# A change to a kernel

A Trainium2 kernel in Tile for eight cores. Each change is traced through the code before it is run; then its result is given, and at the end why.

## The inputs

From the reference program:

~~~python
D_MODEL = 1024
BATCH = 1
SEQ = 512
DEPTH = 2
N_MIXERS = 2
N_A_LAYERS = (DEPTH + 1) // 2
N_B_LAYERS = DEPTH // 2
CONV_KERNEL = 31
POOL_WINDOWS = (2, 4, 8, 16)
N_POOL_GROUPS = len(POOL_WINDOWS)
POOL_GROUP_DIM = D_MODEL // N_POOL_GROUPS
D_FF = ((8 * D_MODEL // 3 + 127) // 128) * 128
FFN_CONV_KERNEL = 3
RMS_EPS = 1e-6
LN_EPS = 1e-5
kernel_name = "hybrid_conformerconv_msnpool_convffn"
_drawn_inputs = setup_float32
def setup_float32(seed: int = 0) -> dict:
    key = jax.random.key(0)
    ks = jax.random.split(key, 24)
    f32 = jnp.float32
    D, G, Cg = D_MODEL, N_POOL_GROUPS, POOL_GROUP_DIM
    nrm = lambda k, shape, sc: jax.random.normal(k, shape, f32) * sc
    gain = lambda k, shape: 1.0 + 0.05 * jax.random.normal(k, shape, f32)
    return {
        "x": jax.random.normal(ks[0], (BATCH, SEQ, D), f32),
        "norm_mix": gain(ks[1], (DEPTH, D)),
        "norm_ffn": gain(ks[2], (DEPTH, D)),
        "conv_w_pw1": nrm(ks[3], (N_A_LAYERS, D, 2 * D), D ** -0.5),
        "conv_b_pw1": nrm(ks[4], (N_A_LAYERS, 2 * D), 0.02),
        "conv_w_dw": nrm(ks[5], (N_A_LAYERS, CONV_KERNEL, D), CONV_KERNEL ** -0.5),
        "conv_b_dw": nrm(ks[6], (N_A_LAYERS, D), 0.02),
        "conv_ln_g": gain(ks[7], (N_A_LAYERS, D)),
        "conv_ln_b": nrm(ks[8], (N_A_LAYERS, D), 0.02),
        "conv_w_pw2": nrm(ks[9], (N_A_LAYERS, D, D), D ** -0.5),
        "conv_b_pw2": nrm(ks[10], (N_A_LAYERS, D), 0.02),
        "pool_w": nrm(ks[11], (N_B_LAYERS, G, Cg, Cg), Cg ** -0.5),
        "pool_b": nrm(ks[12], (N_B_LAYERS, D), 0.02),
        "pool_scale": gain(ks[13], (N_B_LAYERS, D)),
        "ffn_w_up": nrm(ks[14], (DEPTH, D, 2 * D_FF), D ** -0.5),
        "ffn_w_dw": nrm(ks[15], (DEPTH, FFN_CONV_KERNEL, D_FF), FFN_CONV_KERNEL ** -0.5),
        "ffn_b_dw": nrm(ks[16], (DEPTH, D_FF), 0.02),
        "ffn_w_down": nrm(ks[17], (DEPTH, D_FF, D), D_FF ** -0.5),
        "final_norm": gain(ks[18], (D,)),
    }
def setup_float32(seed=0):
    import zlib
    import numpy as np
    out = dict(_drawn_inputs(seed))
    spreads = {}
    factors = {'conv_b_pw1': 4.253,
     'conv_ln_b': 5.035,
     'conv_b_pw2': 3.193,
     'pool_b': 4.289,
     'ffn_b_dw': 4.644}
    for name, (base, spread) in spreads.items():
        noise = np.random.default_rng([zlib.crc32(name.encode()), seed]).standard_normal(out[name].shape)
        drawn = base * np.exp(spread * noise) if base else spread * noise
        out[name] = __import__('jax').numpy.asarray(drawn.astype(out[name].dtype))
    for name, factor in factors.items():
        out[name] = (out[name] * factor).astype(out[name].dtype)
    return out
def setup_inputs():
    return {k: jnp.asarray(v).astype(jnp.bfloat16) for k, v in setup_float32(0).items()}
~~~

## The kernel

This version passes the check below.

~~~python
from concourse import mybir
import concourse.bass as bass
import ml_dtypes
import numpy as np
BF = mybir.dt.bfloat16
F32 = mybir.dt.float32
I32 = mybir.dt.int32
ALU = mybir.AluOpType
ACT = mybir.ActivationFunctionType
NCH = 2
D = 1024
S = 512
P = 128
KT = 8
FFC = 352
MT = [(0, 128), (128, 128), (256, 96)]
TW = S // NCH
TS = TW // 8
HALO = 16
RMS_EPS = 1e-6
LN_EPS = 1e-5
WINS = (2, 4, 8, 16)
ALL = ("core_a", "core_b", "hbm")
def input_shard_spec():
    return {
        "conv_w_dw": (None, None, ALL),
        "conv_b_dw": (None, ALL),
        "ffn_w_dw": (None, None, ALL),
        "ffn_b_dw": (None, ALL),
        "ffn_w_down": (None, ALL, None),
    }
def kernel(tc, ins, outs):
    nc = tc.nc
    out = outs[0]
    x = ins["x"]
    TT, TSC, STT = nc.vector.tensor_tensor, nc.vector.tensor_scalar, nc.vector.scalar_tensor_tensor
    MM = nc.tensor.matmul
    with (
        tc.manual_schedule(),
        tc.sbuf_pool(name="w", bufs=1) as wp,
        tc.sbuf_pool(name="a", bufs=1) as ap_,
        tc.sbuf_pool(name="t", bufs=2) as tp,
        tc.psum_pool(name="pu", bufs=3) as pu,
        tc.psum_pool(name="pd", bufs=2) as pd,
        tc.psum_pool(name="pc", bufs=1) as pc,
    ):
        NX = S // P
        xt = [wp.tile([P, D], BF, name=f"xt{j}") for j in range(NX)]
        for j in range(2):
            nc.sync.dma_start(out=xt[j][:], in_=x[0, j * P:(j + 1) * P, :])
        pa = wp.tile([P, P], BF, name="pa")
        nc.vector.memset(pa[:], 0.0)
        nc.scalar.dma_start(out=pa[0:16, :], in_=ins["norm_mix"].rearrange("l (k p) -> (l k) p", p=P))
        nc.scalar.dma_start(out=pa[16:47, :], in_=ins["conv_w_dw"][0])
        nc.scalar.dma_start(out=pa[47:48, :], in_=ins["conv_b_dw"][0:1, :])
        ident = wp.tile([P, P], BF, name="ident")
        nc.gpsimd.memset(ident[:], 1.0)
        nc.gpsimd.affine_select(out=ident[:], in_=ident[:], compare_op=ALU.is_equal, fill=0.0, base=0,
                                pattern=[[-1, P]], channel_multiplier=1)
        ones = wp.tile([P, P], BF, name="ones")
        nc.vector.memset(ones[:], 1.0 / D)
        half = wp.tile([P, P], F32, name="half")
        nc.vector.memset(half[:], 0.5)
        pb = wp.tile([P, P], BF, name="pb")
        nc.vector.memset(pb[:], 0.0)
        tiny = wp.tile([P, 1], F32, name="tiny")
        nc.vector.memset(tiny[:], 0.0)
        nc.scalar.activation(tiny[:], tiny[:], ACT.Tanh)
        eps = {}
        for e in (RMS_EPS, LN_EPS):
            b = np.float32(8 * e).astype(ml_dtypes.bfloat16)
            if float(b) > 8 * e:
                b = np.nextafter(b, ml_dtypes.bfloat16(0))
            a = np.nextafter(b, ml_dtypes.bfloat16(1))
            n = int(round(P * (8 * e - float(b)) / (float(a) - float(b))))
            t = wp.tile([P, 64], BF, name=f"eps{len(eps)}")
            nc.gpsimd.memset(t[:], float(b))
            if n:
                nc.gpsimd.memset(t[0:n, :], float(a))
            eps[e] = t
        pid = nc.partition_id()
        SYNC = mybir.DependencyInfo(mybir.DependencyClass.Sync, mybir.DependencyReason.DATA)
        w1 = wp.tile([P, KT, 2, P], BF, name="w1")
        for h in (1, 0):
            nc.sync.dma_start(
                out=w1[:, :, h, :],
                in_=ins["conv_w_pw1"][0, :, bass.ds(pid * P + h * D, P)].rearrange("(k p) e -> p k e", p=P))
        for j in range(2, NX):
            nc.sync.dma_start(out=xt[j][:], in_=x[0, j * P:(j + 1) * P, :])
        nc.sync.dma_start(out=pb[0:2, :], in_=ins["conv_b_pw1"][0].rearrange("(h e) -> h e", h=2)[:, bass.ds(pid * P, P)])
        r8 = lambda n: ins[n].rearrange("l (k p) -> (l k) p", p=P)
        for i, n in enumerate(["conv_ln_g", "conv_ln_b"]):
            nc.scalar.dma_start(out=pb[8 + 8 * i:16 + 8 * i, :], in_=r8(n))
        nc.scalar.dma_start(out=pb[24:40, :], in_=r8("norm_ffn"))
        fw = ins["ffn_w_dw"]
        fb = ins["ffn_b_dw"]
        for m, (m0, mw) in enumerate(MT):
            nc.scalar.dma_start(out=pb[64 + 8 * m:70 + 8 * m, 0:mw], in_=fw[:, :, m0:m0 + mw].rearrange("l t f -> (l t) f"))
            nc.scalar.dma_start(out=pb[70 + 8 * m:72 + 8 * m, 0:mw], in_=fb[:, m0:m0 + mw])
        for i, n in enumerate(["conv_b_pw2", "pool_b", "pool_scale"]):
            nc.scalar.dma_start(out=pb[40 + 8 * i:48 + 8 * i, :], in_=r8(n))
        w2 = wp.tile([P, KT, D], BF, name="w2")
        wup = [wp.tile([P, KT, 2, FFC], BF, name="wup0"), w2[:, :, 0:2 * FFC].rearrange("p k (h f) -> p k h f", h=2)]
        wdn = [wp.tile([P, 3, D], BF, name=f"wdn{l}") for l in range(2)]
        pw = wp.tile([P, 4, 2, 256], BF, name="pw")
        npw = wp.tile([P, 4, 2, 256], BF, name="npw")
        plsb = wp.tile([P, D], BF, name="plsb")
        gfb = wp.tile([P, 256], BF, name="gfb")
        queue = []
        def big(out_, in_):
            d = nc.sync.dma_start(out=out_, in_=in_)
            if len(queue) >= 2:
                tc.add_manual_dep(d.ins, queue[-2].ins.name, SYNC, reason="two weight loads in flight")
            queue.append(d)
        def load_w2():
            for i in range(4):
                big(w2[:, 2 * i:2 * i + 2, :], ins["conv_w_pw2"][0, 256 * i:256 * (i + 1), :].rearrange("(k p) e -> p k e", p=P))
        def load_up(l):
            for i in range(2):
                for h in range(2):
                    big(wup[l][:, 4 * i:4 * i + 4, h, :],
                        ins["ffn_w_up"][l, 512 * i:512 * (i + 1), bass.ds(pid * FFC + h * 2816, FFC)].rearrange("(k p) f -> p k f", p=P))
        def load_dn(l):
            big(wdn[l][:, 0:2, :], ins["ffn_w_down"][l, 0:256, :].rearrange("(k p) e -> p k e", p=P))
            big(wdn[l][0:96, 2, :], ins["ffn_w_down"][l, 256:352, :])
        def load_pool():
            big(pw[:], ins["pool_w"][0].rearrange("g (k p) e -> p g k e", p=P))
            big(plsb[:], ins["pool_scale"][0:1, :].partition_broadcast(P))
            for q in range(4):
                big(gfb[q * TS:(q + 1) * TS, :], ins["final_norm"][q * 256:(q + 1) * 256].unsqueeze(0).partition_broadcast(TS))
        load_w2()
        load_up(0)
        load_dn(0)
        load_pool()
        AB = [pc.tile([P, 512], F32, name=f"A{c}") for c in range(NCH)]
        def params(src, name):
            ps = pd.tile([P, P], BF, name="dn")
            nc.tensor.transpose(ps[:], src[:], ident[:])
            o = wp.tile([P, P], F32, name=name)
            nc.vector.tensor_copy(o[:], ps[:])
            return o
        prA = params(pa, "prA")
        gmix = [prA[:, 0:8], prA[:, 8:16]]
        wdw = prA[:, 16:47]
        bdw = prA[:, 47:48]
        diag = wp.tile([P, 31, P], BF, name="diag")
        def diags(k0, k1):
            nc.gpsimd.affine_select(out=diag[:, k0:k1, :], in_=wdw[:, k0:k1].unsqueeze(2).to_broadcast([P, k1 - k0, P]),
                                    compare_op=ALU.is_equal, fill=0.0, base=0,
                                    pattern=[[0, k1 - k0], [-1, P]], channel_multiplier=1)
        def bc(col, w):
            return col.unsqueeze(2).to_broadcast([P, KT, w])
        def bk(row, w, k=KT):
            return row.unsqueeze(1).to_broadcast([P, k, w])
        def sums(c, w):
            return AB[c][:, 0:KT * w].rearrange("p (k t) -> p k t", k=KT)
        MS = pc.tile([P, 8, 64], F32, name="ms")
        slots = []
        def stat(w):
            slots.append(w)
            return MS[:, len(slots) % 8, 0:w]
        def meansq(sq, w, e=None):
            ps = stat(w)
            if e:
                MM(ps, ones[:], eps[e][:, 0:w], start=True, stop=False)
            for k in range(KT):
                MM(ps, ones[:], sq[:, k, :], start=(k == 0 and not e), stop=(k == KT - 1))
            return ps
        def rsqrt(v, w):
            y = tp.tile([P, w], F32, name="ry")
            a = tp.tile([P, w], F32, name="ra")
            b = tp.tile([P, w], F32, name="rb")
            yield TSC(y[:].bitcast(I32), v.bitcast(I32), -0.5, float(0x5F3759DF), ALU.mult, ALU.add)
            yield TT(a[:], y[:], y[:], ALU.mult)
            yield TT(a[:], a[:], v, ALU.mult)
            yield TSC(b[:], a[:], 0.375, -1.25, ALU.mult, ALU.add)
            yield TT(b[:], b[:], a[:], ALU.mult)
            yield STT(y[:], b[:], 1.875, y[:], ALU.add, ALU.mult)
            return y
        def drain(gen):
            while True:
                try:
                    next(gen)
                except StopIteration as e:
                    return e.value
        XT = [ap_.tile([P, KT, TW], BF, name=f"XT{c}") for c in range(NCH)]
        ss = [wp.tile([P, 2], F32, name=f"ss{c}") for c in range(NCH)]
        sqd = wp.tile([P, D], BF, name="sqd")
        def xpose(c):
            for i in range(2):
                j = 2 * c + i
                ps = pd.tile([P, KT, P], BF, name="dn")
                for k in range(KT):
                    nc.tensor.transpose(ps[:, k, :], xt[j][:, k * P:(k + 1) * P], ident[:])
                nc.scalar.activation(sqd[:], xt[j][:], ACT.Square, scale=1.0 / 32, accum_out=ss[c][:, i:i + 1])
                nc.vector.tensor_copy(XT[c][:, :, i * P:(i + 1) * P], ps[:])
                yield 0.9, 0
            TSC(ss[c][:], ss[c][:], RMS_EPS, None, ALU.add)
        def rhalf(c, rs):
            dr = tp.tile([P, 2, P], F32, name="dr")
            ps = pd.tile([P, TW], F32, name="dn")[:]
            for i in range(2):
                TSC(dr[:, i, :], ident[:], rs[:, i:i + 1], None, ALU.mult)
            for i in range(2):
                MM(ps[:, i * P:(i + 1) * P], half[:], dr[:, i, :], start=True, stop=True)
            return ps
        diags(0, 8)
        xpg = xpose(0)
        for _ in xpg:
            pass
        steps = rsqrt(ss[0][:], 2)
        rs0 = None
        for k in range(KT):
            if k < 4:
                nc.gpsimd.tensor_scalar(w1[:, k + 4, 1, :], w1[:, k + 4, 1, :], gmix[0][:, k + 4:k + 5], None, ALU.mult)
                TSC(w1[:, k, 1, :], w1[:, k, 1, :], gmix[0][:, k:k + 1], None, ALU.mult)
            if rs0 is None:
                try:
                    next(steps)
                except StopIteration as e:
                    rs0 = e.value
        for k in range(KT):
            TSC(w1[:, k, 0, :], w1[:, k, 0, :], gmix[0][:, k:k + 1], None, ALU.mult)
        for k0 in (8, 16, 24):
            diags(k0, min(k0 + 8, 31))
        ub = ap_.tile([P, 30 + S], BF, name="ub")
        nc.vector.memset(ub[:, 0:30], 0.0)
        prB = params(pb, "prB")
        lng, lnb = [prB[:, 8 + 8 * i:16 + 8 * i] for i in range(2)]
        gffn = [prB[:, 24:32], prB[:, 32:40]]
        fdw = [[[prB[:, 64 + 8 * m + 3 * l + t:65 + 8 * m + 3 * l + t] for t in range(3)] for m in range(3)] for l in range(2)]
        fdb = [[prB[:, 70 + 8 * m + l:71 + 8 * m + l] for m in range(3)] for l in range(2)]
        b2h = wp.tile([P, KT], BF, name="b2h")
        nc.vector.tensor_copy(b2h[:], prB[:, 40:48])
        sbf = wp.tile([P, KT], F32, name="sbf")
        TT(sbf[:], prB[:, 48:56], prB[:, 56:64], ALU.mult)
        sbh = wp.tile([P, KT], BF, name="sbh")
        nc.vector.tensor_copy(sbh[:], sbf[:])
        sbl = wp.tile([P, KT], BF, name="sbl")
        TT(sbl[:], sbf[:], sbh[:], ALU.subtract)
        b1h = wp.tile([P, 2], F32, name="b1h")
        TSC(b1h[:], prB[:, 0:2], 0.5, None, ALU.mult)
        ict = wp.tile([P, 4, 2, 2 * TS], F32, name="ict")
        for g, w in enumerate(WINS):
            nc.gpsimd.memset(ict[:, g, :, :], 1.0 / w)
            for t in range(w - 1):
                nc.gpsimd.memset(ict[:, g, :, t:t + 1], 1.0 / (t + 1))
        ic0 = ap_.tile([P, 4, 2, TS], F32, name="ic0")
        ics = [ic0[:], ict[:, :, :, TS:]]
        acts = [ap_.tile([P, 3, 2 + S], BF, name=f"act{l}") for l in range(2)]
        for l in range(2):
            nc.gpsimd.memset(acts[l][:, :, 0:2], 0.0)
        SND = [ap_.tile([P, 9, KT, TS], BF, name=f"snd{c}") for c in range(NCH)]
        nc.gpsimd.memset(SND[0][:, 0, :, :], 0.0)
        NPC = 2
        MPP = KT // NPC
        U = [ap_.tile([P, 8, TS], BF, name=f"U_{c}") for c in range(NCH)]
        H1 = [[ap_.tile([P, 8, KT, TS], BF, name=f"H1_{l}_{c}") for c in range(NCH)] for l in range(2)]
        RCV = [[[ap_.tile([P, 8, MPP, TS], BF, name=f"rcv{l}_{c}_{q}") for q in range(NPC)]
                for c in range(NCH)] for l in range(2)]
        RCH = [[ap_.tile([P, 8, MPP, HALO], BF, name=f"rch{c}_{q}") for q in range(NPC)] for c in range(NCH)]
        XH = [ap_.tile([P, 9, KT, HALO], BF, name=f"xh_{c}") for c in range(NCH)]
        Y = [ap_.tile([P, 8, 256], BF, name=f"Y_{c}") for c in range(NCH)]
        allb = [t[:] for t in U + XH + H1[0] + H1[1] + Y] + [t[:] for l in RCV for c in l for t in c] + [t[:] for c in RCH for t in c]
        nsem = NCH * (1 + 1 + 1 + 2 * NPC + 1 + NPC + 1)
        with tc.collective(replica_groups=[list(range(8))], shared_outs=allb, sems=nsem) as cc:
            sems = list(cc.sems)
            def send(dst, src, **kw):
                s = sems.pop()
                inc = cc.remote_dma_broadcast_einops(dst, src, remote_sem=s, **kw)
                cc.wait_inc(s, inc, acquire=[dst])
            def allgather(dst, h):
                send(dst[:].rearrange("p r k t -> p r (k t)"), h[:].rearrange("p k t -> p (k t)"), repeat="R p f -> S p R f")
            done = set()
            def until(flag):
                while flag not in done:
                    yield 0, 0.1
            xown = [ap_.tile([P, KT, TS], BF, name=f"xown{c}") for c in range(NCH)]
            hi = {(1, c): ap_.tile([P, KT, HALO + TS], BF, name=f"x1h{c}") for c in range(NCH)}
            lo = {}
            for c in range(NCH):
                for i in (2, 3):
                    hi[i, c] = ap_.tile([P, KT, TS], BF, name=f"x{i}h{c}")
                for i in (1, 2, 3):
                    lo[i, c] = ap_.tile([P, KT, TS], BF, name=f"x{i}l{c}")
            def split(i, c, src):
                h = hi[i, c][:, :, HALO:] if i == 1 else hi[i, c][:]
                nc.scalar.copy(h, src)
                TT(lo[i, c][:], src, h, ALU.subtract)
            def norm(c, src, w, gain, name):
                sq = tp.tile([P, KT, w], BF, name="sq")
                nc.scalar.activation(sq[:], src, ACT.Square)
                hg = tp.tile([P, KT, w], F32, name="hg")
                TT(hg[:], src, bc(gain, w), ALU.mult)
                yield 0, 0.5
                ps = meansq(sq, w, RMS_EPS)
                yield 0.3, 0.2
                y = drain(rsqrt(ps, w))
                h = tp.tile([P, KT, w], BF, name=name)
                TT(h[:], hg[:], bk(y[:], w), ALU.mult)
                yield 0, 1.7
                return h
            def conv_a(c):
                if c:
                    yield 0, 2.0
                    yield from xpose(c)
                    yield 0, 1.0
                    rs = drain(rsqrt(ss[c][:], 2))
                    yield 0, 1.0
                else:
                    rs = rs0
                sw = {}
                for h in (1, 0):
                    pp = pu.tile([P, TW], F32, name="up")[:]
                    for k in range(KT):
                        MM(pp, w1[:, k, h, :], XT[c][:, k, :], start=(k == 0), stop=(k == KT - 1))
                    if h:
                        rh = rhalf(c, rs)
                    sw[h] = tp.tile([P, TW], F32, name=f"sw{h}")
                    nc.scalar.copy(sw[h][:], pp)
                    TT(sw[h][:], sw[h][:], rh, ALU.mult)
                    if h:
                        th = tp.tile([P, TW], F32, name="th")
                        nc.scalar.activation(th[:], sw[1][:], ACT.Tanh, bias=b1h[:, 1:2])
                        nc.gpsimd.tensor_scalar(th[:], th[:], 1.0, None, ALU.add)
                    yield 1.05, 0
                o = c * TW
                STT(ub[:, 30 + o:30 + o + TW], sw[0][:], b1h[:, 0:1], th[:], ALU.add, ALU.mult)
                nc.gpsimd.tensor_copy(xown[c][:], XT[c][:, :, bass.ds(pid * TS, TS)])
                if c == 0:
                    nc.gpsimd.tensor_copy(ic0[:], ict[:, :, :, bass.ds((pid + 7) // 8 * TS, TS)])
                yield 0, 1.3
                pv = pu.tile([P, TW], F32, name="up")[:]
                for k in range(31):
                    MM(pv, diag[:, k, :], ub[:, o + k:o + k + TW], start=(k == 0), stop=(k == 30))
                    if k % 8 == 7:
                        yield 1.05, 0
                v = tp.tile([P, TW], BF, name="v")
                nc.scalar.activation(v[:], pv, ACT.Identity, bias=bdw)
                done.add(("conv", c))
                yield 0.9, 0.4
                send(U[c][:], v[:].rearrange("p (s t) -> p s t", s=8), rearrange="R p S t -> S p R t")
            def conv_b(c):
                yield 0, 1.3
                u = U[c]
                mean = meansq(u, TS)
                yield 0.25, 0.2
                dl = tp.tile([P, KT, TS], F32, name="dl")
                TT(dl[:], u[:], bk(mean, TS), ALU.subtract)
                po = sums(c, TS)
                MM(po, ident[:], xown[c][:], start=True, stop=False)
                MM(po, ident[:], bc(b2h[:], TS), start=False, stop=False)
                yield 0.35, 0.2
                sq = tp.tile([P, KT, TS], BF, name="sq")
                nc.scalar.activation(sq[:], dl[:], ACT.Square)
                TT(dl[:], dl[:], bc(lng, TS), ALU.mult)
                yield 0, 0.45
                ps = meansq(sq, TS, LN_EPS)
                yield 0.3, 0.2
                r = drain(rsqrt(ps, TS))
                TT(dl[:], dl[:], bk(r[:], TS), ALU.mult)
                TT(dl[:], dl[:], bc(lnb, TS), ALU.add)
                yield 0, 2.1
                vv = tp.tile([P, KT, TS], BF, name="vv")
                nc.scalar.activation(vv[:], dl[:], ACT.Silu)
                yield 0, 0.4
                for m in range(KT):
                    for k in range(KT):
                        MM(po[:, m, :], w2[:, k, m * P:(m + 1) * P], vv[:, k, :], start=False, stop=(m == KT - 1 and k == KT - 1))
                yield 1.75, 0.1
                h = yield from norm(c, po, TS, gffn[0], "h")
                allgather(H1[0][c], h)
                split(1, c, po)
                yield 0, 0.8
                send(XH[c][:, 1:9, :, :].rearrange("p r k t -> p r (k t)"), hi[1, c][:, :, TS:], repeat="R p k t -> S p R (k t)")
                if c == 0:
                    nc.gpsimd.memset(XH[c][:, 0, :, :], 0.0)
                else:
                    yield from until(("xh", 0))
                    nc.gpsimd.tensor_copy(XH[c][:, 0, :, :], XH[c - 1][:, 8, :, :])
                nc.gpsimd.tensor_copy(hi[1, c][:, :, 0:HALO], XH[c][:, bass.ds(pid, 1), :, :].squeeze(1))
                done.add(("xh", c))
                if c == NCH - 1:
                    load_up(1)
                    load_dn(1)
                yield 0, 1.4
            def fold_pool():
                yield 0, 27.0
                for k in range(2):
                    TT(pw[:, :, k, :], pw[:, :, k, :], plsb[:].rearrange("p (g e) -> p g e", g=4), ALU.mult)
                    yield 0, 2.0
                TSC(npw[:], pw[:], -1.0, None, ALU.mult)
            def ffn(l, c):
                if c:
                    yield from until(("up", l, c - 1))
                H = H1[l][c]
                act = acts[l]
                hid = tp.tile([P, 3, TW], BF, name="hid")
                o = 2 + c * TW
                def up(m, h):
                    m0, mw = MT[m]
                    pp = pu.tile([P, TW], F32, name="up")
                    for k in range(KT):
                        MM(pp[0:mw, :], wup[l][:, k, h, m0:m0 + mw], H[:, :, k, :], start=(k == 0), stop=(k == KT - 1))
                    return pp
                sgs = []
                for m, (m0, mw) in enumerate(MT):
                    pA = up(m, 0)
                    yield 1.05, 0
                    nc.scalar.activation(act[0:mw, m, o:o + TW], pA[0:mw, :], ACT.Identity)
                    t0 = tp.tile([P, TW], F32, name=f"t0{m}")
                    nc.scalar.activation(t0[0:mw, :], pA[0:mw, :], ACT.Identity, bias=fdb[l][m][0:mw], scale=fdw[l][m][2][0:mw])
                    STT(t0[0:mw, :], act[0:mw, m, o - 1:o - 1 + TW], fdw[l][m][1][0:mw], t0[0:mw, :], ALU.mult, ALU.add)
                    STT(t0[0:mw, :], act[0:mw, m, o - 2:o - 2 + TW], fdw[l][m][0][0:mw], t0[0:mw, :], ALU.mult, ALU.add)
                    sgs.append((t0, tp.tile([P, TW], F32, name=f"sg{m}")))
                for m, (m0, mw) in enumerate(MT):
                    t0, sg = sgs[m]
                    nc.scalar.activation(sg[0:mw, :], t0[0:mw, :], ACT.Silu)
                    pG = up(m, 1)
                    yield 1.05, 0
                    TT(hid[0:mw, m, :], pG[0:mw, :], sg[0:mw, :], ALU.mult)
                done.add(("up", l, c))
                if l and c == 0:
                    yield from until(("snd", 1))
                snd = SND[c]
                if l == 0 and c:
                    yield from until(("snd", 0))
                    nc.gpsimd.tensor_copy(snd[:, 0, :, HALO:], SND[c - 1][:, 8, :, HALO:])
                pq = {}
                def down(i, ks):
                    if i not in pq:
                        pq[i] = pd.tile([P, 2, TW], F32, name="dn") if i < 2 else pu.tile([P, 2, TW], F32, name="up")
                    for j in range(2):
                        for k in ks:
                            mw = MT[k][1]
                            MM(pq[i][:, j, :], wdn[l][0:mw, k, (2 * i + j) * P:(2 * i + j + 1) * P], hid[0:mw, k, :],
                               start=(k == 0 and j == 0), stop=(k == 2 and j == 1))
                for i in range(3):
                    down(i, (0, 1))
                    yield 0.55, 0
                for i in range(4):
                    down(i, (2,) if i < 3 else (0, 1, 2))
                    dst = snd[:, 1:9, 2 * i:2 * i + 2, :]
                    src = pq[i][:].rearrange("p m (s t) -> p s m t", s=8)
                    if i % 2 == 0:
                        nc.scalar.copy(dst, src)
                    else:
                        nc.scalar.copy(dst[:, :, 0, :], src[:, :, 0, :])
                        nc.vector.tensor_copy(dst[:, :, 1, :], src[:, :, 1, :])
                    yield (0.27, 0) if i < 3 else (0.8, 0)
                    if i % 2:
                        q = i // 2
                        ms = slice(q * MPP, (q + 1) * MPP)
                        if i == 3:
                            yield 0, 0.4
                        send(RCV[l][c][q][:], snd[:, 1:9, ms, :], rearrange="R p S m w -> S p R m w")
                        if l == 0:
                            sh = tp.tile([P, 8, MPP, HALO], BF, name="sh")
                            nc.gpsimd.tensor_copy(sh[:], snd[:, 0:8, ms, HALO:])
                            send(RCH[c][q][:], sh[:], rearrange="R p S m w -> S p R m w")
                if l == 0:
                    done.add(("snd", c))
            def reduce(l, c):
                W = TS + (HALO if l == 0 else 0)
                A = sums(c, W)
                i = 1 if l == 0 else 3
                MM(A, ident[:], hi[i, c][:], start=True, stop=False)
                MM(A[:, :, W - TS:], ident[:], lo[i, c][:], start=False, stop=False)
                yield 0.35, 1.2
                for q in range(NPC):
                    ks = slice(q * MPP, (q + 1) * MPP)
                    for r in range(8):
                        MM(A[:, ks, W - TS:], ident[:], RCV[l][c][q][:, r, :, :], start=False, stop=(l == 1 and q == NPC - 1 and r == 7))
                    yield 0.5, 0
                if l == 0:
                    for q in range(NPC):
                        ks = slice(q * MPP, (q + 1) * MPP)
                        for r in range(8):
                            MM(A[:, ks, 0:HALO], ident[:], RCH[c][q][:, r, :, :], start=False, stop=(q == NPC - 1 and r == 7))
                    yield 0.5, 0
                return A
            def pool_mix(c):
                yield from until(("xh", c))
                A = yield from reduce(0, c)
                hp = yield from norm(c, A, TS + HALO, gmix[1], "hp")
                split(2, c, A[:, :, HALO:])
                Sm = pu.tile([P, KT, TS], F32, name="up")[:]
                for g, w in enumerate(WINS):
                    for j in range(w):
                        MM(Sm[:, 2 * g:2 * g + 2, :], ident[:], hp[:, 2 * g:2 * g + 2, HALO - j:HALO - j + TS],
                           start=(g == 0 and j == 0), stop=(g == 3 and j == w - 1))
                pin = tp.tile([P, KT, TS], BF, name="pin")
                TT(pin[:].rearrange("p (g k) t -> p g k t", k=2), Sm.rearrange("p (g k) t -> p g k t", k=2), ics[c], ALU.mult)
                po = sums(c, TS)
                MM(po, ident[:], hi[2, c][:], start=True, stop=False)
                MM(po, ident[:], lo[2, c][:], start=False, stop=False)
                MM(po, ident[:], bc(sbh[:], TS), start=False, stop=False)
                MM(po, ident[:], bc(sbl[:], TS), start=False, stop=False)
                pwv = lambda t, m, k: t[:, m // 2, k, (m % 2) * P:(m % 2 + 1) * P]
                for m in range(KT):
                    for k in range(2):
                        MM(po[:, m, :], pwv(npw, m, k), hp[:, m // 2 * 2 + k, HALO:], start=False, stop=False)
                yield 1.9, 0.1
                for m in range(KT):
                    for k in range(2):
                        MM(po[:, m, :], pwv(pw, m, k), pin[:, m // 2 * 2 + k, :], start=False, stop=(m == KT - 1 and k == 1))
                yield 0.45, 0.1
                h = yield from norm(c, po, TS, gffn[1], "h")
                allgather(H1[1][c], h)
                split(3, c, po)
                yield 0, 2.1
            def final(c):
                A = yield from reduce(1, c)
                sq = tp.tile([P, KT, TS], BF, name="sq")
                nc.scalar.activation(sq[:], A, ACT.Square)
                xf = tp.tile([P, KT, TS], BF, name="xf")
                nc.vector.tensor_copy(xf[:], A)
                yield 0, 0.5
                ps = stat(1)
                MM(ps, ones[:], eps[RMS_EPS][:, 0:1], start=True, stop=False)
                for k in range(KT):
                    for q in range(4):
                        MM(ps[q * TS:(q + 1) * TS, :], sq[:, k, :], ones[:, 0:1], start=False, stop=(k == KT - 1))
                pt = pu.tile([P, 2, P], BF, name="up")
                for k in range(KT):
                    q = k // 2
                    nc.tensor.transpose(pt[q * TS:(q + 1) * TS, k % 2, :], xf[:, k, :], ident[:])
                yield 0.6, 0
                r = drain(rsqrt(ps, 1))
                yt = tp.tile([P, 256], BF, name="yt")
                STT(yt[:], pt[:].rearrange("t k p -> t (k p)"), r[:], gfb[:], ALU.mult, ALU.mult)
                yield 0, 1.6
                send(Y[c][:], yt[:], repeat="R t d -> S t R d")
                yield 0, 2.0
                for q in range(4):
                    eng = nc.sync if q % 2 == 0 else nc.scalar
                    eng.dma_start(
                        out=out[0, c * TW:(c + 1) * TW, q * 256:(q + 1) * 256].rearrange("(r t) d -> t r d", r=8),
                        in_=Y[c][q * TS:(q + 1) * TS, :, :])
            def chain(c):
                yield from conv_a(c)
                yield from conv_b(c)
                yield from ffn(0, c)
                yield from pool_mix(c)
                yield from ffn(1, c)
                yield from final(c)
            live = [[0.0, c, chain(c)] for c in range(NCH)] + [[0.0, NCH, fold_pool()]]
            t = 0.0
            while live:
                ready = [g for g in live if g[0] <= t + 1e-9]
                if not ready:
                    t = min(g[0] for g in live)
                    continue
                g = min(ready, key=lambda g: g[1])
                try:
                    cost, lat = next(g[2])
                    t += cost
                    g[0] = t + lat
                except StopIteration:
                    live.remove(g)
~~~

## The check

Each version is built for the chip and then run in the instruction-level simulator with its race detector on. The run must end, and the outputs must be finite and agree with the reference within bounds. A version can fail by a data race, a semaphore race, a deadlock, NaN or inf, wrong values, a read of memory that it has not written, or a refusal by the build. The simulator fills memory that was never written with NaN and refuses most reads of bytes that still belong to an earlier tile. Tile gives a tile its slot at its first write; tiles of one tag take their slots in the order in which the code first writes them, while other ready work may be reordered; a deadlock over slots is found when the kernel is built. The race detector takes semaphore waits and drains, with what follows from them, as order. Queue order serves between TensorE's matmuls and transposes, except in the row-tile case below; on another engine it does not order a compute instruction's write after an earlier compute instruction's read, whatever the distance. It also counts as data races, when nothing orders them, two engines on one PSUM bank and 32-partition quadrant, reads included; two matmuls from different row tiles of one tiling mode into one bank and quadrant; and two Pool instructions in which different Q7 cores both read or both write the same 16 partitions, the cores being counted from each operand's start partition. A wait on an engine's compute instruction covers its earlier compute instructions. Most reads of SBUF or PSUM bytes last written under another tensor's name are refused, padding included.

## Change 1, to the kernel above

~~~diff
--- before.py
+++ after.py
@@ -537,13 +537,14 @@
                     eng.dma_start(
                         out=out[0, c * TW:(c + 1) * TW, q * 256:(q + 1) * 256].rearrange("(r t) d -> t r d", r=8),
                         in_=Y[c][q * TS:(q + 1) * TS, :, :])
+            rank = {}
             def chain(c):
-                yield from conv_a(c)
-                yield from conv_b(c)
-                yield from ffn(0, c)
-                yield from pool_mix(c)
-                yield from ffn(1, c)
-                yield from final(c)
+                for i, stage in enumerate((conv_a(c), conv_b(c), ffn(0, c), pool_mix(c), ffn(1, c), final(c))):
+                    rank[c] = (i in (0, 2, 4), i, c)
+                    yield from stage
+            rank[NCH] = (True, 9, 0)
+            for c in range(NCH):
+                rank[c] = (True, 0, c)
             live = [[0.0, c, chain(c)] for c in range(NCH)] + [[0.0, NCH, fold_pool()]]
             t = 0.0
             while live:
@@ -551,7 +552,7 @@
                 if not ready:
                     t = min(g[0] for g in live)
                     continue
-                g = min(ready, key=lambda g: g[1])
+                g = min(ready, key=lambda g: rank[g[1]])
                 try:
                     cost, lat = next(g[2])
                     t += cost
~~~

### Trace

1. The diff has three parts.
 - `rank = {}` is added, and `chain(c)` now walks six stages and sets `rank[c] = (i in (0, 2, 4), i, c)` before each.
 - Start ranks are set: `rank[NCH] = (True, 9, 0)` for `fold_pool`, `(True, 0, c)` for the chains.
 - The pick becomes `key=lambda g: rank[g[1]]`. No instruction, shape, buffer or semaphore count changes. Only the order in which instructions are issued moves, under `tc.manual_schedule()`.

2. Names. `rank` holds keys 0, 1 and 2 before `live` is built, so the lookup cannot miss. The six stage calls only create generators, so nothing issues early. `False` sorts before `True`, so `conv_b`, `pool_mix` and `final` come first. Among `conv_a` and the two `ffn`s the earlier stage wins. `fold_pool` stays last, as before.

3. PSUM slots: can a third `dn` be wanted while `down` holds two? `down(0)` and `down(1)` hold both `pd` slots over yields. `ffn(0,1)` waits on `until(("snd", 0))`, and `ffn(1,0)` waits on `until(("snd", 1))`, so those pairs stay apart. `ffn(1,1)` starts only after `("up", 1, 0)`, and chain 0 then has the smaller rank with yields of latency 0 through its downs. `conv_b`, `pool_mix` and `final` take no `dn`. In `pu` each chain holds at most one tile over a yield (`pp`, `pv`, `pq[2]` or `pt`), so two of three slots. No shortage.

4. Shared buffers between chains. `ub`: both chains rank `(True, 0, c)` in `conv_a`, so chain 0 writes its columns before chain 1 convolves. `acts`, `SND` and `XH` are guarded by `until`. `wup[1]` overlays `w2`: `load_up(1)` issues at the end of `conv_b(1)`, behind `until(("xh", 0))`, which follows chain 0's reads of `w2`. The statistics in `MS` issue each group whole. Of these, `acts`, `SND`, `XH` and `wup[1]` close by the quoted flags.

5. `npw` and `pw` have no flag. `TSC(npw[:], pw[:], -1.0, None, ALU.mult)` is the only writer of `npw`, in the last step of `fold_pool`. The readers are `MM(po[:, m, :], pwv(npw, m, k), ...)` in `pool_mix`. Only the modelled clock puts one before the other. Question: does `fold_pool` still finish first? The loop is run by hand.

6. First trips.
 - Chain 0 takes 1.05 + 1.05 to t = 2.1, then sleeps to 3.4.
 - Chain 1 sleeps to 4.1. `fold_pool` takes its first `next` here and sleeps 27.0, to 29.1.
 - Chain 0 convolves to 7.45 and enters `conv_b` at 8.35.
 - Interleaving with `conv_a(1)`, chain 0 issues the `w2` matmuls at 15.9 to 17.65, finishes its norm to wake at 22.65, issues `XH` at 23.45 and wakes at 24.85.
 - Chain 1 enters `conv_b` at 21.35 and sleeps to 26.7 after its LayerNorm.
 Up to here chain 0 precedes chain 1 under either key.

7. Middle trips with the new key.
 - At 24.85 chain 0 enters `ffn(0,0)` with rank `(True, 2, 0)`, while chain 1 is `(False, 1, 1)`.
 - Chain 0's ups end at 25.9 and 26.95; chain 1 issues Silu; chain 0 goes to 28.0; chain 1's matmuls run to 29.75.
 - Chain 0 to 30.8; chain 1 starts its norm; chain 0 to 31.85; chain 1 to 32.15; chain 0's last up to 33.2.
 - Chain 0's three downs end at 34.85 and i = 0 at 35.12. Chain 1 does its allgather and sleeps to 35.92. Chain 0 ends i = 3 at 36.46.
 - Chain 1 sends `XH`, loads the next weights and sleeps to 37.86. Chain 0 sleeps 0.4, to 36.86.
 - At 36.46 both sleep, so `fold_pool` issues its `k = 0` product and sleeps to 38.46.

8. The decisive trips.
 - 36.86: chain 0 sends, enters `pool_mix(0)`, runs to 37.21 and wakes at 38.41.
 - 37.86: chain 1 enters `ffn(0,1)`, first up, to 38.91.
 - Chain 0 sums the received pieces to 39.41, 39.91 and 40.41, then sleeps to 40.91.
 - Chain 1 is ready: second up to 41.46. Chain 0 `meansq` to 41.76, wakes 41.96. Chain 1 third up to 42.81.
 - Chain 0 finishes `hp` and sleeps to 44.51. Chain 1: 43.86, then 44.91.
 - At 44.91 chain 0 resumes and issues `Sm`, `pin` and the sixteen `npw` matmuls in one step.
 `fold_pool` was ready from 38.46, but chain 1's `yield 1.05, 0` leaves it ready at every pick, with rank `(True, 2, 1)` ahead of `(True, 9, 0)`. So the `k = 1` product and the `TSC` into `npw` have not been issued.

9. Is the old order different here, or is the model off? Under the old key chain 0 runs `ffn(0,0)` unbroken to 34.41, with chain 1 held in `conv_b`. Both then sleep together, so `fold_pool` steps at 34.41, 38.41 and 40.41, and chain 0 reads `npw` at 41.21. The old margin is 0.8, and the new order loses it by two whole steps.

10. Consequence. `manual_schedule` keeps the issued order on each engine, and the matmuls on `npw` precede its first write in the program. Tile can derive only a write-after-read edge from that order, never the missing read-after-write. `npw` is a `bufs=1` tile with no other writer or memset, so its bytes have never been written when TensorE reads them. Half of `pw` would also be unscaled for chunk 0 (the products with `k = 1`), a wrong value that comes behind.

11. Weighing. Slots, flags and semaphores hold. The read of `npw` before its only write is fixed by the issue order, hence certain on every run. It should show as a read of unwritten memory, caught at the build or in the simulator. If it were let through, NaN would follow in `po`. Forecast: an unwritten read.

Verdict before the run: it reads memory that it has not written, or goes out of bounds (chance of passing: 4 in 100).

### Result

The version read memory that it had not written, or went out of bounds.

~~~text
concourse.bass_interp.WorkerFailure: Worker process crashed during simulation: 1 (exit code 1), 2 (exit code 1), 3 (exit code 1), 4 (exit code 1), 5 (exit code 1), 6 (exit code 1), 7 (exit code 1), 8 (exit code 1)
Worker 1 raised RuntimeError: Attempt to read data for sbuf tensor npw_173 (id: 24) accessed memory that's uninitialized
(The other workers' errors are in this exception's `raised`, and on stderr.)
~~~

## Trying a fix

Steps 8 and 10 found it: the `npw` that worker 1 could not read is the tile whose only write, the `TSC` closing `fold_pool`, `rank[NCH] = (True, 9, 0)` leaves behind chain 1's `ffn`. `fold_pool` must instead outrank the `ffn` stages; its steps cost nothing.

~~~diff
--- before.py
+++ after.py
@@ -543,5 +543,5 @@
                     rank[c] = (i in (0, 2, 4), i, c)
                     yield from stage
-            rank[NCH] = (True, 9, 0)
+            rank[NCH] = (False, 9, 0)
             for c in range(NCH):
                 rank[c] = (True, 0, c)
~~~

`fold_pool` now sleeps to 27.0, scales `pw` at 29.75 and 32.15 and writes `npw` near 34.3, far ahead of the read at 44.91. Its steps cost 0, so the two chains keep the order that already built, and slots and sends stay as they were. No buffer or semaphore is added. The remaining risk is a race or wrong value later in the reordered chains that the crash hid; the flags and slot counts speak against one. Chance of passing: 90 in 100.

The patched version passed the check.

The run confirms that issuing `fold_pool` earlier ends the unwritten read; the patched version was not run on a chip. The patch cures the fault: write and scaling now precede both uses. It gives up `fold_pool` ranking last, and the order still hangs on the modelled clock. "must instead outrank" is too strong: a `done` flag after the `TSC`, awaited in `pool_mix`, would also order them by the code.

## Why change 1 failed

The deciding rule, that a tile must be written before it is read, comes from the check and the message. No flag ever joined `fold_pool` to `pool_mix`; before the change, only the modelled clock, with moments when both chains slept, protected these lines. A chip would be harmed too: by the code, the matmuls add whatever lies in `npw` into `po` (not run).

The trace in hindsight. Step 8 decided it, after step 5 found the missing flag. Recounted, the times hold: 24.85 into `ffn(0, 0)`, 36.46 and 38.46 for the fold, 44.91 for the read, and 40.41 against 41.21 under the old key.

Step 11 left open "caught at the build or in the simulator"; the message settles the simulator. Step 10's "`manual_schedule` keeps the issued order" rested on the builder's unprinted behaviour, and both results fit it.

The second fault in step 10, `pw` products with `k = 1` unscaled for chunk 0, is real by the code: chain 0's `pw` matmuls come at 47.86, still ahead of the fold. No run shows it, since the `npw` read stops first. The patched version lacks it, because its fold issues the `k = 1` product at 32.15.

To carry over. When a change alters the priority in a generator-driven issue loop, list each tile written by one generator and read by another without a flag, and replay the modelled clock to see whether the writer still issues first.
